# Moving the down-projection weight-block sums of the last feed-forward layer from GpSimd to VectorE

A Trainium2 kernel in raw Bass, reviewed for correctness before it was run.

## The reference

~~~python
import math
import jax, jax.numpy as jnp
from jax import lax
import numpy as np
D_MODEL = 1024
BATCH = 1
SEQ = 512
DEPTH = 2
GRID_W = 64
CTX_LEN = 256
ROPE_THETA = 10000.0
EPS = 1e-6
NEG_INF = -1e30
Q_BLOCK = 128
D_FF = 4 * D_MODEL
MLA_HEADS = 8
MLA_NOPE = 64
MLA_ROPE = 32
MLA_V = 64
MLA_Q_RANK = 256
MLA_KV_RANK = 128
MLA_SCALE = (MLA_NOPE + MLA_ROPE) ** -0.5
DIFF_HEADS = 4
DIFF_HD = 64
DIFF_SCALE = DIFF_HD ** -0.5
GQA_HEADS = 8
GQA_KV_HEADS = 2
GQA_GROUP = GQA_HEADS // GQA_KV_HEADS
GQA_HD = 64
NA_HEADS = 8
NA_HD = 64
NA_WIN_ROWS = 8
NA_WIN_COLS = 16
NA_COL_CHUNK = 16
NA_COL_BAND = NA_COL_CHUNK + NA_WIN_COLS
HEAD_SCALE = GQA_HD ** -0.5
EVEN_SPLITS = (MLA_Q_RANK, MLA_KV_RANK, MLA_ROPE,
               DIFF_HEADS * 2 * DIFF_HD, DIFF_HEADS * 2 * DIFF_HD, DIFF_HEADS * 2 * DIFF_HD)
EVEN_IN = sum(EVEN_SPLITS)
EVEN_MIX = MLA_HEADS * MLA_V + DIFF_HEADS * 2 * DIFF_HD
ODD_SPLITS = (GQA_HEADS * GQA_HD, GQA_KV_HEADS * GQA_HD, GQA_KV_HEADS * GQA_HD,
              NA_HEADS * NA_HD, NA_HEADS * NA_HD, NA_HEADS * NA_HD)
ODD_IN = sum(ODD_SPLITS)
ODD_MIX = GQA_HEADS * GQA_HD + NA_HEADS * NA_HD
kernel_name = 'hybrid_flow_backbone'
def rms_norm(x, g):
    xf = x.astype(jnp.float32)
    y = xf * lax.rsqrt(jnp.mean(xf * xf, axis=-1, keepdims=True) + EPS)
    return (y * g.astype(jnp.float32)).astype(x.dtype)
def modulate(u, shift, scale):
    return u * (1 + scale) + shift
def split_cols(p, sizes):
    return jnp.split(p, np.cumsum(sizes)[:-1].tolist(), axis=-1)
def axial_angles(seq_len, rot_dim):
    t = jnp.arange(seq_len, dtype=jnp.int32)
    row = (t // GRID_W).astype(jnp.float32)
    col = (t % GRID_W).astype(jnp.float32)
    n = rot_dim // 4
    inv = ROPE_THETA ** (-jnp.arange(n, dtype=jnp.float32) / n)
    return jnp.concatenate([row[:, None] * inv, col[:, None] * inv], axis=-1)
def apply_rope(x, ang):
    half = x.shape[-1] // 2
    shape = (1, ang.shape[0]) + (1,) * (x.ndim - 3) + (half,)
    cos = jnp.cos(ang).reshape(shape).astype(x.dtype)
    sin = jnp.sin(ang).reshape(shape).astype(x.dtype)
    x1, x2 = x[..., :half], x[..., half:]
    return jnp.concatenate([x1 * cos - x2 * sin, x2 * cos + x1 * sin], axis=-1)
def sweep_query_blocks(fn, *qs):
    b, s = qs[0].shape[:2]
    nb = s // Q_BLOCK
    blocks = tuple(jnp.moveaxis(q.reshape((b, nb, Q_BLOCK) + q.shape[2:]), 1, 0) for q in qs)
    out = lax.map(lambda a: fn(*a), blocks)
    out = jnp.moveaxis(out, 0, 1)
    return out.reshape((b, s) + out.shape[3:])
def attend_mla(q_nope, q_rope, k_nope, k_rope, v):
    s = (jnp.einsum('bqhd,bkhd->bhqk', q_nope, k_nope)
         + jnp.einsum('bqhr,bkr->bhqk', q_rope, k_rope)).astype(jnp.float32) * MLA_SCALE
    p = jax.nn.softmax(s, axis=-1).astype(v.dtype)
    return jnp.einsum('bhqk,bkhd->bqhd', p, v)
def attend_diff(q, k, v, lam):
    s = jnp.einsum('bqhmd,bkhmd->bhmqk', q, k).astype(jnp.float32) * DIFF_SCALE
    p = jax.nn.softmax(s, axis=-1)
    p = p[:, :, 0] - lam * p[:, :, 1]
    return jnp.einsum('bhqk,bkhv->bqhv', p.astype(v.dtype), v)
def attend_gqa(q, k, v):
    s = jnp.einsum('bqhgd,bkhd->bhgqk', q, k).astype(jnp.float32) * HEAD_SCALE
    p = jax.nn.softmax(s, axis=-1).astype(v.dtype)
    return jnp.einsum('bhgqk,bkhd->bqhgd', p, v)
def neighbourhood_attention(q, k, v, k_ctx, v_ctx, rpb):
    b, s, h, d = q.shape
    rows = s // GRID_W
    win_r = min(NA_WIN_ROWS, rows)
    n_chunks = GRID_W // NA_COL_CHUNK
    q_col = np.arange(GRID_W).reshape(n_chunks, NA_COL_CHUNK)
    band_start = np.clip(q_col[:, 0] - NA_WIN_COLS // 2, 0, GRID_W - NA_COL_BAND)
    key_col = band_start[:, None] + np.arange(NA_COL_BAND)
    win_start = np.clip(q_col - NA_WIN_COLS // 2, 0, GRID_W - NA_WIN_COLS)
    col_mask = ((key_col[:, None, :] >= win_start[..., None])
                & (key_col[:, None, :] < win_start[..., None] + NA_WIN_COLS))
    rel_col_idx = np.clip(key_col[:, None, :] - q_col[..., None] + NA_WIN_COLS - 1,
                          0, 2 * NA_WIN_COLS - 2)
    kg = k.reshape(b, rows, GRID_W, h, d)
    vg = v.reshape(b, rows, GRID_W, h, d)
    qg = q.reshape(b, rows, n_chunks, NA_COL_CHUNK, h, d)
    n_ctx = k_ctx.shape[1]
    def row_block(args):
        r, q_row = args
        r0 = jnp.clip(r - win_r // 2, 0, rows - win_r)
        k_band = lax.dynamic_slice_in_dim(kg, r0, win_r, axis=1)
        v_band = lax.dynamic_slice_in_dim(vg, r0, win_r, axis=1)
        k_sub = k_band[:, :, key_col]
        v_sub = v_band[:, :, key_col]
        s_loc = jnp.einsum('bjqhd,bijkhd->bhjqik', q_row, k_sub).astype(jnp.float32) * HEAD_SCALE
        rel_row = r0 + jnp.arange(win_r) - r + NA_WIN_ROWS - 1
        bias = rpb[:, rel_row[None, None, :, None], rel_col_idx[:, :, None, :]]
        s_loc = jnp.where(col_mask[:, :, None, :], s_loc + bias[None].astype(jnp.float32), NEG_INF)
        s_loc = s_loc.reshape(b, h, n_chunks, NA_COL_CHUNK, win_r * NA_COL_BAND)
        s_ctx = jnp.einsum('bjqhd,bkhd->bhjqk', q_row, k_ctx).astype(jnp.float32) * HEAD_SCALE
        p = jax.nn.softmax(jnp.concatenate([s_ctx, s_loc], axis=-1), axis=-1).astype(v.dtype)
        p_ctx = p[..., :n_ctx]
        p_loc = p[..., n_ctx:].reshape(b, h, n_chunks, NA_COL_CHUNK, win_r, NA_COL_BAND)
        return (jnp.einsum('bhjqk,bkhd->bjqhd', p_ctx, v_ctx)
                + jnp.einsum('bhjqik,bijkhd->bjqhd', p_loc, v_sub))
    out = lax.map(row_block, (jnp.arange(rows), jnp.moveaxis(qg, 1, 0)))
    return jnp.moveaxis(out, 0, 1).reshape(b, s, h, d)
def even_mixer(a_lat, a_ctx, w_in, w_out, mla_q_norm, mla_w_uq, mla_kv_norm, mla_w_ukv,
               diff_lambda, diff_subln, lam_init, ang_mla, ang_head, want_ctx):
    lp = diff_lambda.astype(jnp.float32)
    lam = jnp.exp(jnp.sum(lp[0] * lp[1])) - jnp.exp(jnp.sum(lp[2] * lp[3])) + lam_init
    def project(a, rope):
        b, t, _ = a.shape
        cq, ckv, kr, dq, dk, dv = split_cols(a @ w_in, EVEN_SPLITS)
        q = (rms_norm(cq, mla_q_norm) @ mla_w_uq).reshape(b, t, MLA_HEADS, MLA_NOPE + MLA_ROPE)
        kv = (rms_norm(ckv, mla_kv_norm) @ mla_w_ukv).reshape(b, t, MLA_HEADS, MLA_NOPE + MLA_V)
        qn, qr = q[..., :MLA_NOPE], q[..., MLA_NOPE:]
        kn, v = kv[..., :MLA_NOPE], kv[..., MLA_NOPE:]
        dq = dq.reshape(b, t, DIFF_HEADS, 2, DIFF_HD)
        dk = dk.reshape(b, t, DIFF_HEADS, 2, DIFF_HD)
        dv = dv.reshape(b, t, DIFF_HEADS, 2 * DIFF_HD)
        if rope:
            qr, kr = apply_rope(qr, ang_mla), apply_rope(kr, ang_mla)
            dq, dk = apply_rope(dq, ang_head), apply_rope(dk, ang_head)
        return qn, qr, kn, kr, v, dq, dk, dv
    def merge(o_mla, o_diff):
        b, t = o_mla.shape[:2]
        o_diff = rms_norm(o_diff, diff_subln) * (1.0 - lam_init)
        return jnp.concatenate([o_mla.reshape(b, t, -1), o_diff.reshape(b, t, -1)], axis=-1) @ w_out
    qn_c, qr_c, kn_c, kr_c, v_c, dq_c, dk_c, dv_c = project(a_ctx, False)
    qn, qr, kn, kr, v, dq, dk, dv = project(a_lat, True)
    cat = lambda u, w: jnp.concatenate([u, w], axis=1)
    kn_all, kr_all, v_all = cat(kn_c, kn), cat(kr_c, kr), cat(v_c, v)
    dk_all, dv_all = cat(dk_c, dk), cat(dv_c, dv)
    o_lat = merge(sweep_query_blocks(lambda a, b: attend_mla(a, b, kn_all, kr_all, v_all), qn, qr),
                  sweep_query_blocks(lambda a: attend_diff(a, dk_all, dv_all, lam), dq))
    o_ctx = None
    if want_ctx:
        o_ctx = merge(attend_mla(qn_c, qr_c, kn_c, kr_c, v_c), attend_diff(dq_c, dk_c, dv_c, lam))
    return o_lat, o_ctx
def odd_mixer(a_lat, a_ctx, w_in, w_out, gqa_qk_norm, na_rpb, ang_head, want_ctx):
    def project(a, rope):
        b, t, _ = a.shape
        gq, gk, gv, nq, nk, nv = split_cols(a @ w_in, ODD_SPLITS)
        gq = rms_norm(gq.reshape(b, t, GQA_KV_HEADS, GQA_GROUP, GQA_HD), gqa_qk_norm[0])
        gk = rms_norm(gk.reshape(b, t, GQA_KV_HEADS, GQA_HD), gqa_qk_norm[1])
        gv = gv.reshape(b, t, GQA_KV_HEADS, GQA_HD)
        nq = nq.reshape(b, t, NA_HEADS, NA_HD)
        nk = nk.reshape(b, t, NA_HEADS, NA_HD)
        nv = nv.reshape(b, t, NA_HEADS, NA_HD)
        if rope:
            gq, gk = apply_rope(gq, ang_head), apply_rope(gk, ang_head)
        return gq, gk, gv, nq, nk, nv
    def merge(o_gqa, o_na):
        b, t = o_gqa.shape[:2]
        return jnp.concatenate([o_gqa.reshape(b, t, -1), o_na.reshape(b, t, -1)], axis=-1) @ w_out
    gq_c, gk_c, gv_c, nq_c, nk_c, nv_c = project(a_ctx, False)
    gq, gk, gv, nq, nk, nv = project(a_lat, True)
    gk_all = jnp.concatenate([gk_c, gk], axis=1)
    gv_all = jnp.concatenate([gv_c, gv], axis=1)
    o_lat = merge(sweep_query_blocks(lambda a: attend_gqa(a, gk_all, gv_all), gq),
                  neighbourhood_attention(nq, nk, nv, nk_c, nv_c, na_rpb))
    o_ctx = None
    if want_ctx:
        o_ctx = merge(attend_gqa(gq_c, gk_c, gv_c), attend_gqa(nq_c[:, :, :, None], nk_c, nv_c))
    return o_lat, o_ctx
def channel_mixer(a, w1, w2):
    return jnp.square(jax.nn.relu(a @ w1)) @ w2
def setup_inputs(seed: int = 0) -> dict:
    key = jax.random.key(seed)
    ks = jax.random.split(key, 22)
    n_even, n_odd = (DEPTH + 1) // 2, DEPTH // 2
    f32 = jnp.float32
    nrm = lambda k, shape: jax.random.normal(k, shape, f32)
    lin = lambda k, shape, fan_in: nrm(k, shape) * fan_in ** -0.5
    gain = lambda k, shape: 1.0 + 0.02 * nrm(k, shape)
    return {
        'x': nrm(ks[0], (BATCH, SEQ, D_MODEL)),
        'c': nrm(ks[1], (BATCH, D_MODEL)),
        'ctx': nrm(ks[2], (BATCH, CTX_LEN, D_MODEL)),
        'c_ctx': nrm(ks[3], (D_MODEL,)),
        'w_ada': lin(ks[4], (DEPTH, D_MODEL, 6 * D_MODEL), D_MODEL),
        'b_ada': 0.01 * nrm(ks[5], (DEPTH, 6 * D_MODEL)),
        'norm_g': gain(ks[6], (DEPTH, 4, D_MODEL)),
        'w_ff1': lin(ks[7], (DEPTH, D_MODEL, D_FF), D_MODEL),
        'w_ff2': lin(ks[8], (DEPTH, D_FF, D_MODEL), D_FF),
        'w_in_even': lin(ks[9], (n_even, D_MODEL, EVEN_IN), D_MODEL),
        'w_out_even': lin(ks[10], (n_even, EVEN_MIX, D_MODEL), EVEN_MIX),
        'mla_q_norm': gain(ks[11], (n_even, MLA_Q_RANK)),
        'mla_w_uq': lin(ks[12], (n_even, MLA_Q_RANK, MLA_HEADS * (MLA_NOPE + MLA_ROPE)), MLA_Q_RANK),
        'mla_kv_norm': gain(ks[13], (n_even, MLA_KV_RANK)),
        'mla_w_ukv': lin(ks[14], (n_even, MLA_KV_RANK, MLA_HEADS * (MLA_NOPE + MLA_V)), MLA_KV_RANK),
        'diff_lambda': 0.1 * nrm(ks[15], (n_even, 4, DIFF_HD)),
        'diff_subln': gain(ks[16], (n_even, 2 * DIFF_HD)),
        'w_in_odd': lin(ks[17], (n_odd, D_MODEL, ODD_IN), D_MODEL),
        'w_out_odd': lin(ks[18], (n_odd, ODD_MIX, D_MODEL), ODD_MIX),
        'gqa_qk_norm': gain(ks[19], (n_odd, 2, GQA_HD)),
        'na_rpb': 0.1 * nrm(ks[20], (n_odd, NA_HEADS, 2 * NA_WIN_ROWS - 1, 2 * NA_WIN_COLS - 1)),
    }
def reference(x, c, ctx, c_ctx, w_ada, b_ada, norm_g, w_ff1, w_ff2,
              w_in_even, w_out_even, mla_q_norm, mla_w_uq, mla_kv_norm, mla_w_ukv,
              diff_lambda, diff_subln, w_in_odd, w_out_odd, gqa_qk_norm, na_rpb):
    seq = x.shape[1]
    ang_mla = axial_angles(seq, MLA_ROPE)
    ang_head = axial_angles(seq, GQA_HD)
    silu_c, silu_cc = jax.nn.silu(c), jax.nn.silu(c_ctx)
    h, hc = x, ctx
    for layer in range(DEPTH):
        want_ctx = layer < DEPTH - 1
        mod = jnp.split((silu_c @ w_ada[layer] + b_ada[layer])[:, None, :], 6, axis=-1)
        mod_c = jnp.split(silu_cc @ w_ada[layer] + b_ada[layer], 6, axis=-1)
        g = norm_g[layer]
        a_lat = modulate(rms_norm(h, g[0]), mod[0], mod[1])
        a_ctx = modulate(rms_norm(hc, g[0]), mod_c[0], mod_c[1])
        i = layer // 2
        if layer % 2 == 0:
            lam_init = 0.8 - 0.6 * math.exp(-0.3 * layer)
            o_lat, o_ctx = even_mixer(a_lat, a_ctx, w_in_even[i], w_out_even[i], mla_q_norm[i], mla_w_uq[i],
                                      mla_kv_norm[i], mla_w_ukv[i], diff_lambda[i], diff_subln[i],
                                      lam_init, ang_mla, ang_head, want_ctx)
        else:
            o_lat, o_ctx = odd_mixer(a_lat, a_ctx, w_in_odd[i], w_out_odd[i], gqa_qk_norm[i], na_rpb[i],
                                     ang_head, want_ctx)
        h = h + mod[2] * rms_norm(o_lat, g[1])
        f = channel_mixer(modulate(rms_norm(h, g[2]), mod[3], mod[4]), w_ff1[layer], w_ff2[layer])
        h = h + mod[5] * rms_norm(f, g[3])
        if want_ctx:
            hc = hc + mod_c[2] * rms_norm(o_ctx, g[1])
            fc = channel_mixer(modulate(rms_norm(hc, g[2]), mod_c[3], mod_c[4]), w_ff1[layer], w_ff2[layer])
            hc = hc + mod_c[5] * rms_norm(fc, g[3])
    return h
_drawn_inputs = setup_inputs
def setup_inputs(seed=0):
    import zlib
    import numpy as np
    out = dict(_drawn_inputs(seed))
    spreads = {}
    factors = {'b_ada': 2.724,
     'mla_q_norm': 8.0,
     'mla_kv_norm': 8.0,
     'diff_subln': 18.868,
     'gqa_qk_norm': 8.0,
     'na_rpb': 8.0}
    for name, (base, spread) in spreads.items():
        noise = np.random.default_rng([zlib.crc32(name.encode()), seed]).standard_normal(out[name].shape)
        drawn = base * np.exp(spread * noise) if base else spread * noise
        out[name] = __import__('jax').numpy.asarray(drawn.astype(out[name].dtype))
    for name, factor in factors.items():
        out[name] = (out[name] * factor).astype(out[name].dtype)
    return out
~~~

## The kernel before

This version passed the check below.

Parts that the change does not touch are left out, as marked.

~~~python
from contextlib import ExitStack
import numpy as np
import concourse.bass as bass
from concourse import mybir
F32 = mybir.dt.float32
F32R = mybir.dt.float32r
BF16 = mybir.dt.bfloat16
I32 = mybir.dt.int32
ALU = mybir.AluOpType
ACT = mybir.ActivationFunctionType
AX = mybir.AxisListType
P = 128
D = 1024
KT = D // P
SEQ, CTX = 512, 256
TOK = SEQ + CTX
NT, NTL = TOK // P, SEQ // P
DFF = 4 * D
GRID_W, ROWS = 64, 8
EPS = 1e-6
ROOT_LEAD = 0.27405555171785
ROOT_QUADS = ((-4.242050888879672, 5.265481587217275), (-0.903497811293243, 1.7068188973033844))
RSTD_GAIN = D ** 0.5 * ROOT_LEAD
UW = 256
UE = KT * UW
MLA_H, NOPE, ROPE, QH = 8, 64, 32, 96
MLA_SCALE = float(QH) ** -0.5
HEAD_SCALE = 0.125
LAM_INIT = 0.8 - 0.6
CHUNKS, CC, BAND = 4, 16, 32
BAND_START = [min(max(CC * j - 8, 0), GRID_W - BAND) for j in range(CHUNKS)]
EVEN_STARTS = [0, 256, 416, 672, 928, 1184, 1440, 1696]
ODD_STARTS = [UW * u for u in (3, 4, 2, 5, 6)]
ODD_KINDS = ["gq", "gq", "nq", "nq", "gkv", "nk", "nk", "nv", "nv"]
ODD_PART = [0, 1, 0, 1, 0, 0, 1, 0, 1]
FF_CHUNKS = DFF // (2 * UW)
ADA_FIRST, ADA_EARLY = 8, 12
EARLY_OF_UNIT = [2, 2, 1, 1, 1, 1, 2, 2]
C_G, C_B, C_C, C_QG, C_KG, C_SUB, C_END = 0, 64, 160, 176, 178, 179, 180
K_ID, K_ONE, K_SEL, K_END = 0, 128, 256, 258
T_CH, T_SH, T_CM, T_SM, T_END = 0, 32, 96, 112, 144
N_DIFF, N_EVEN = 24, 72
# ... lines 43 to 59 left out
def build(nc, x, ctx, cols, rows, consts, tables, na_bias, w_ada, w_ada_t, w_ff1, w_ff2, w_in_even,
# ... lines 61 to 63 left out
    N_GQA, N_ODD = 32, len(rounds)
    N_GROUPS = N_GQA // 2 + N_ODD - N_GQA
# ... lines 66 to 87 left out
    with ExitStack() as stack:
        sem = lambda name: stack.enter_context(nc.semaphore(name))
# ... lines 90 to 96 left out
        KB = 1024
# ... lines 98 to 100 left out
        H = at[0]
        h = place("h", [P, NT, D], F32)
        dq2 = place("dq2", [P, 8, TOK], F32R, H)
        A = at[0]
        ahi = place("ahi", [P, KT, TOK], F32R)
        alo = place("alo", [P, KT, TOK], F32R)
        B = at[0]
        xn = place("xn", [P, NT, D], F32)
        C = at[0]
# ... lines 110 to 151 left out
        G = at[0]
# ... lines 153 to 224 left out
        ps = stack.enter_context(nc.psum_tensor("ps", [P, 8 * 512], F32))
# ... lines 226 to 392 left out
        G_QR = G_IN0 + 8 * NT
        G_V = G_QR + NT
# ... lines 395 to 400 left out
        G_END = G_OUT1 + 2 * NTL
        S_DIFF = 2 * N_DIFF
        S_TOTAL = S_DIFF + N_EVEN - N_DIFF
        V_TOTAL = N_DIFF + (N_EVEN - N_DIFF) // 2
# ... lines 405 to 439 left out
        NORM_READY = {"pre00": 0, "pre01": 3, "pre10": 6, "pre11": 8}
        QUARTERED = {W_OUT0: 0, W_OUT0 + 3: 1, W_FF0: 2, W_FF0 + 1: 3, W_IN1: 4, W_IN1 + 1: 5,
                     W_OUT1: 6, W_OUT1 + 3: 7, W_FF1: 8}
        OUT0_ORDER, OUT1_ORDER = (4, 5, 6, 7, 0, 1, 2, 3), tuple(range(KT))
        XN = {"pre00": 0, "pre01": 6, "pre10": 12, "pre11": 18}
        RES = {"00": 0, "01": 6, "10": 12, "11": 16}
        TS = {"pre00": 0, "pre01": 16, "pre10": 32, "pre11": 48}
        PRODUCTS_END = {"pre01": G_IN1, "pre11": G_END}
        POST = {"in0": 0, "qr": 6, "in1": 7}
# ... lines 449 to 453 left out
        LAST_GATE = {"pre01": ("gate00", 1, 1), "pre11": ("gate10", 0, 1)}
        TURNED_EARLY = {"pre01": 2, "pre11": 2}
        F1_LAST, F2_LAST = 32, 16 * NT
        SEVEN = (1, 2, 3, 7, 5, 6, 4)
        WEIGHT_BLOCKS = ("b11", "b21", "b22", "t3", "t1", "t2", "t4")
        TOKEN_BLOCKS = ("a11", "a12", "s4", "s3", "s1", "s2", "a22")
        TOKEN_ORDER = ("a11", "s3", "a12", "a22", "s1", "s2", "s4")
        TOKEN_ORDER_LAST = ("a11", "a21", "a12", "a22")
        WEIGHT_ORDER_LAST = ("b11", "b21", "b12", "b22")
        def up_raw(c, half):
            return loads_ff1 + (4 * c - 2 if c else 0) + half
        def down_raw(c, half):
            return loads_ff1 + (4 * c + 4 if c < 7 else 30) + half
        def raw_value(r):
            return 16 * (r // 2 - 3)
        def up_slot(half):
            return (W_FF1 + half) % 2
        def weight_count(c, name):
            return 7 * c + (WEIGHT_ORDER_LAST if c == 7 else WEIGHT_BLOCKS).index(name) + 1
        def token_count(c, name):
# ... lines 474 to 476 left out
        def token_slot(name):
            return TOKEN_BLOCKS.index("s3" if name == "a21" else name)
        def weight_block(name):
            half = 0 if name[2] == "1" else 1
            src = raw[down_raw(0, half) % 2][:, :, :].rearrange("p k n -> p (k n)").rearrange("p (k n) -> p k n", n=512)
# ... lines 482 to 570 left out
        def _(sp):
# ... lines 572 to 587 left out
            def ff_load(layer, kind, chunk, half, r, unit_before):
                if unit_before is not None:
                    sp.wait_ge(s_lo, unit_before + 1)
                src = (w_ff1 if kind == 1 else w_ff2)[layer][bass.ds(chunk * 2 + half, 1), :, :].rearrange("c p n -> p (c n)")
                sp.dma_start(raw[r % 2][:, :, :].rearrange("p k n -> p (k n)"), src).then_inc(s_raw[r % 2], 16)
            def band_moves():
                sp.wait_ge(s_gf, G_OUT1)
# ... lines 595 to 646 left out
            def straight(r0, r1):
                for r in range(r0, r1):
# ... lines 649 to 659 left out
                    if kind == "bias":
                        dst = dst.rearrange("p k n -> p (k n)")
                    sp.dma_start(dst, src).then_inc(s_raw[r % 2], 16)
            def ada_load(i, after_weights=False):
                if after_weights:
# ... lines 665 to 667 left out
                src = w_ada_t[bass.ds(i, 1), :, :].rearrange("c p n -> p (c n)")
                sp.dma_start(raw[1][:, :, :].rearrange("p k n -> p (k n)"), src).then_inc(s_raw[1], 16)
            def ff_with_modulation(r0, w0):
                ff_load(0, 1, 0, 0, r0, w0 - 2)
# ... lines 672 to 685 left out
            def ff_by_blocks(r0, w0):
                def load(kind, c, half):
                    r = (up_raw if kind == 1 else down_raw)(c, half)
                    src = (w_ff1 if kind == 1 else w_ff2)[1][2 * c + half]
                    sp.dma_start(raw[r % 2][:, :, :].rearrange("p k n -> p (k n)"), src).then_inc(s_raw[r % 2], 16)
                def blocks_taken(c, half):
                    sp.wait_ge(s_blo, weight_count(c, ("b21", "b22")[half]))
                    sp.wait_ge(s_wsum, 4 * c + (4, 3)[half])
                for half in range(2):
                    sp.wait_ge(s_lo, w0 - 1 + half)
# ... lines 696 to 734 left out
        def wait_raw(eng, r):
            if r < 8:
                eng.wait_ge(s_first[r], 16)
            else:
                eng.wait_ge(s_raw[r % 2], 16 * (r // 2 - 3))
        def raw_slot(r):
            return first_raw[r % 7] if r < 8 else raw[r % 2]
        @block.tensor
        def _(pe):
# ... lines 744 to 1089 left out
            def ff_by_blocks(w0):
# ... lines 1091 to 1100 left out
                def product(c, j):
                    pe.wait_ge(s_vlo, token_count(c, TOKEN_BLOCKS[j]))
                    pe.wait_ge(s_blo, weight_count(c, WEIGHT_BLOCKS[j]))
                    slot = (7 * c + j) % 4
                    for t in range(2):
# ... lines 1106 to 1113 left out
                def last_down():
                    pe.wait_ge(s_vlo, token_count(7, "a22"))
                    for i, (t, half) in enumerate(last_halves(NTL)):
                        g = F2_LAST + 98 + i
                        if i in (0, 2):
                            pe.wait_ge(s_blo, weight_count(7, ("b21", "b22")[half]))
                        pe.wait_ge(s_f2f, g - 3)
                        a = slice(P * (t % 2), P * (t % 2) + P)
# ... lines 1122 to 1479 left out
        def _(act):
            ac = [0]
            def split_hi(w, dyn=0, dyn_end=0, dyn_raw=0):
                r = raw_of_unit[w]
                act.wait_ge(s_raw[r % 2], 16 * (r // 2 - 3) + dyn_raw)
                if w >= 2:
                    end, value = unit_end(w - 2)
                    act.wait_ge(end, value + dyn_end)
                act.activation(whi[w % 2][:, :, :], raw[r % 2][:, :, :], ACT.Copy).then_inc(s_hi, 1)
            def split_hi_quarter(w, j):
                r = raw_of_unit[w]
                if j == 0:
                    act.wait_ge(s_raw[r % 2], 16 * (r // 2 - 3))
                    if w not in (W_FF0, W_FF1):
                        act.wait_ge(*unit_end(w - 2))
# ... lines 1495 to 1497 left out
            def split_hi_part(w, j):
                r = raw_of_unit[w]
                if j == 0:
                    act.wait_ge(s_raw[r % 2], 16 * (r // 2 - 3))
                    if w >= 2:
                        act.wait_ge(*unit_end(w - 2))
# ... lines 1504 to 1526 left out
            def norm_entry(pre, w, extra, last=None):
# ... lines 1528 to 1530 left out
                def second_unit(i):
                    if pre == "pre01":
                        if i == 1:
                            split_hi_quarter(w + 1, 3)
                    elif i in (1, 2, 3, 4) and (pre != "pre11" or i < 4):
                        split_hi_part(w + 1, i - 1 if pre != "pre11" else i)
                split_groups(pre, 0, at_step)
# ... lines 1538 to 1580 left out
            def ff_boundary(layer, f2_last):
# ... lines 1582 to 1597 left out
                quarter = lambda j: lambda: split_hi_quarter(W_IN1, j)
                second = lambda j: lambda: split_hi_quarter(W_IN1 + 1, j)
                norm_entry(pre, W_IN1, {1: [quarter(1)], 3: [quarter(2)], 4: [last_tile], 5: [quarter(3)],
                                        6: [second(0)], 7: [second(1)], 8: [second(2), second(3)]})
            def copy_group(name):
                n = tg_index[name]
# ... lines 1604 to 1618 left out
                if bias is not None:
                    ins = act.activation(dst, src, ACT.Identity, bias=bias, scale=scale)
                elif scale is not None:
                    ins = act.activation(dst, src, ACT.Copy, scale=scale)
                else:
# ... lines 1624 to 1651 left out
            def side_copy(job):
# ... lines 1653 to 1655 left out
                if kind == "qr":
                    a_ = span(t)
                    act.activation(qr_hi[:, a, a_], bank(7, a_.stop - a_.start), ACT.Copy,
                                   scale=MLA_SCALE).then_inc(s_jobh, 1)
                elif kind == "dif":
                    a_ = span(t)
                    act.activation(dif_hi[:, a, a_], bank(7, a_.stop - a_.start), ACT.Copy,
# ... lines 1663 to 1671 left out
            def input_projection(layer, w0, g):
                n_units = 8 if layer == 0 else 9
                groups_of = inproj0 if layer == 0 else inproj1
                for u in range(n_units):
# ... lines 1676 to 1686 left out
                    for t in range(NT if layer == 0 else in1_tiles[u]):
# ... lines 1688 to 1700 left out
                        else:
                            kind = ODD_KINDS[u]
                            if kind == "gkv":
# ... lines 1704 to 1706 left out
                                act.activation(gv[:, t, :], src[:, P:UW], ACT.Copy).then_inc(s_gf, 1)
                            elif kind in turned_spans:
                                spans = turned_spans[kind]
                                e = 2 * ODD_PART[u] + t // len(spans)
# ... lines 1711 to 1923 left out
            def ff_by_blocks():
                def up_hi(c, half):
                    w, r, slot = W_FF1 + 2 * c + half, up_raw(c, half), up_slot(half)
                    act.wait_ge(s_raw[r % 2], raw_value(r))
                    act.wait_ge(s_f1, F1_LAST + 4 * c - 2 + 2 * half)
                    act.activation(whi[slot][:, :, :], raw[r % 2][:, :, :], ACT.Copy).then_inc(s_hi, 1)
# ... lines 1930 to 1947 left out
                def weight_part(c, name):
                    n = weight_count(c, name) - 1
                    if name[0] == "b":
                        r = down_raw(c, int(name[2]) - 1)
                        act.wait_ge(s_raw[r % 2], raw_value(r))
                    else:
                        act.wait_ge(s_wsum, 4 * c + ("t3", "t1", "t2", "t4").index(name) + 1)
                    if n >= 4:
                        act.wait_ge(s_f2, product_end((n - 4) // 7, (n - 4) % 7))
# ... lines 1957 to 1959 left out
                for c in range(-1, 7):
# ... lines 1961 to 1966 left out
                    if c >= 0:
                        for name in ("b22", "t3", "t1", "t2"):
                            weight_part(c, name)
                    hidden(c + 1, 1)
                    token_part(c + 1, "a11")
                    if c >= 0:
                        weight_part(c, "t4")
                    token_part(c + 1, "s3" if c < 6 else "a21")
                    if c < 6:
                        up_hi(c + 2, 0)
                    hidden(c + 1, 2)
                    weight_part(c + 1, "b11")
                    weight_part(c + 1, "b21")
                hidden(7, 3)
                token_part(7, "a12")
                token_part(7, "a22")
                weight_part(7, "b12")
                weight_part(7, "b22")
                for half in range(2):
                    copy_group(("gate11", 0, half))
# ... lines 1987 to 2032 left out
            output_projection(1, W_OUT1, G_OUT1)
            ff_by_blocks()
        @block.gpsimd
        def _(pool):
            def zero_rows(par):
                pool.memset(slots[par][ROPE:64, 1, :, :].bitcast(F32), 0.0).then_inc(s_zero, 1)
                pool.wait_ge(s_zero, par + 1)
            links = [0]
            def link(ins):
                links[0] += 1
                ins.then_inc(s_pool, 1)
                pool.wait_ge(s_pool, links[0])
            def normalize_first(ready, tiles_):
                pool.wait_ge(s_rstd, NORM_READY["pre00"] + ready)
                for t in tiles_:
                    pool.tensor_scalar(h[:, t, :], h[:, t, :], norm_rstd[:, 8 + t:9 + t], 1.0,
                                       ALU.mult, ALU.mult).then_inc(s_xn, 1)
            normalize_first(1, (0, 1))
            normalize_first(2, (2,))
            pool.wait_ge(s_xn, NTL)
            normalize_first(3, (4, 5))
            pool.wait_ge(s_g, G_QR)
            pool.wait_ge(s_lo, W_OUT0)
            pool.wait_ge(s_ada, 4 * ADA_EARLY)
            zero_rows(0)
            for i in range(N_EVEN):
                pool.wait_ge(s_ri, i + 1)
                n = P * len(even_ktiles(evens[i][2]))
                if i < N_DIFF:
                    a, b = even_probs(i)
                    link(pool.tensor_scalar(b[:, 0:n], b[:, 0:n], ratio[:, i % 4:i % 4 + 1], 1.0, ALU.mult, ALU.mult))
                    pool.tensor_tensor(a[:, 0:n], a[:, 0:n], b[:, 0:n], ALU.add).then_inc(s_pn, 1)
                else:
                    part, c = even_probs(i)[0][:, 0:n], first_score(i) % 4
                    pool.tensor_scalar(part, part, rinv[:, c:c + 1], 1.0, ALU.mult, ALU.mult).then_inc(s_pn, 1)
                if i == N_DIFF:
                    pool.wait_ge(s_s, S_DIFF)
                    pool.wait_ge(s_pn, i + 1)
                    zero_rows(1)
            for i in range(N_ODD):
                pool.wait_ge(s_i1, i + 1)
                for m, part in enumerate(odd_probs(i)):
                    c = 2 * (i % 4) + m
                    last = pool.tensor_scalar(part, part, rinv1[:, c:c + 1], 1.0, ALU.mult, ALU.mult)
                last.then_inc(s_n1, 1)
            def weight_sums(c):
                for half in range(2):
                    r = down_raw(c, half)
                    pool.wait_ge(s_raw[r % 2], raw_value(r))
                first, second = weight_sum[0][:, :, :], weight_sum[1][:, :, :]
                if c:
                    pool.wait_ge(s_blo, weight_count(c - 1, "t2"))
                pool.tensor_tensor(second, weight_block("b22"), weight_block("b12"), ALU.subtract).then_inc(s_wsum, 1)
                if c:
                    pool.wait_ge(s_blo, weight_count(c - 1, "t4"))
                pool.tensor_tensor(first, weight_block("b12"), weight_block("b11"), ALU.subtract).then_inc(s_wsum, 1)
                pool.wait_ge(s_blo, weight_count(c, "t3"))
                pool.wait_ge(s_wsum, 4 * c + 2)
                pool.tensor_tensor(second, weight_block("b22"), first, ALU.subtract).then_inc(s_wsum, 1)
                pool.wait_ge(s_blo, weight_count(c, "t1"))
                pool.wait_ge(s_wsum, 4 * c + 3)
                pool.tensor_tensor(first, second, weight_block("b21"), ALU.subtract).then_inc(s_wsum, 1)
            for c in range(7):
                weight_sums(c)
        @block.vector
        def _(dve):
            vc = [0]
            posts = [0]
            def link(ins):
                note(ins)
                dve.wait_ge(s_vc, vc[0])
            def note(ins):
                vc[0] += 1
                ins.then_inc(s_vc, 1)
            def split_lo(w, dyn=0):
                dve.wait_ge(s_hi, w + 1 + dyn)
                r = raw_of_unit[w]
                dve.tensor_tensor(wlo[w % 2][:, :, :], raw[r % 2][:, :, :], whi[w % 2][:, :, :].bitcast(F32),
                                  ALU.subtract).then_inc(s_lo, 1)
            def split_lo_quarter(w, j):
                dve.wait_ge(s_hi_part, 3 * QUARTERED[w] + j + 1) if j < 3 else dve.wait_ge(s_hi, w + 1)
                if w == W_FF0 and j == 0:
                    dve.wait_ge(*unit_end(w - 2))
                r = raw_of_unit[w]
                part = slice(2 * j, 2 * j + 2)
                hi, lo = weight_parts(w)
                ins = dve.tensor_tensor(lo[:, part, :], raw[r % 2][:, part, :], hi[:, part, :].bitcast(F32), ALU.subtract)
                ins.then_inc(s_lo_part, 1) if j < 3 else ins.then_inc(s_lo, 1)
            def split_lo_part(w, j):
                dve.wait_ge(s_hi, w + 1)
                r = raw_of_unit[w]
                part = slice(2 * j, 2 * j + 2)
                ins = dve.tensor_tensor(wlo[w % 2][:, part, :], raw[r % 2][:, part, :],
                                        whi[w % 2][:, part, :].bitcast(F32), ALU.subtract)
                if j == 3:
                    ins.then_inc(s_lo, 1)
            def inverse_root(c0, n, dst):
                v, a, y, f = chv[:, c0:c0 + n], cha[:, c0:c0 + n], chy[:, c0:c0 + n], dst[:, c0:c0 + n]
                (p0, q0), (p1, q1) = ROOT_QUADS
                link(dve.tensor_scalar(y.bitcast(I32), v.bitcast(I32), -0.5, float(0x5f3759df), ALU.mult, ALU.add))
                if n <= 2:
                    for c in range(c0, c0 + n):
                        note(dve.scalar_tensor_tensor(out=cha[:, c:c + 1], in0=chy[:, c:c + 1], scalar=chv[:, c:c + 1],
                                                      in1=chy[:, c:c + 1], op0=ALU.mult, op1=ALU.mult))
                    dve.wait_ge(s_vc, vc[0])
                else:
                    link(dve.tensor_tensor(a, y, y, ALU.mult))
                    link(dve.tensor_tensor(a, a, v, ALU.mult))
                note(dve.scalar_tensor_tensor(out=f, in0=a, scalar=p0, in1=a, op0=ALU.add, op1=ALU.mult))
# ... lines 2142 to 2166 left out
            def copy_group(name):
# ... lines 2168 to 2171 left out
                if is_split_group(name):
# ... lines 2173 to 2175 left out
                    if stacked:
                        dve.scalar_tensor_tensor(out=hi[64:P], in0=src[0:64], scalar=scale, in1=hi[0:64].bitcast(F32),
                                                 op0=ALU.mult, op1=ALU.subtract)
                        ins = dve.scalar_tensor_tensor(out=other[0:64], in0=src[64:P], scalar=scale,
                                                       in1=other[64:P].bitcast(F32), op0=ALU.mult, op1=ALU.subtract)
                    elif scale is None:
                        ins = dve.tensor_tensor(other, src, hi.bitcast(F32), ALU.subtract)
                    else:
                        ins = dve.scalar_tensor_tensor(out=other, in0=src, scalar=scale, in1=hi.bitcast(F32),
                                                       op0=ALU.mult, op1=ALU.subtract)
                    ins.then_inc(s_tgd, 1)
                    return
                dst, scale, bias = group_out(name)
                src = group_in(name, dst)
                if bias is not None:
                    ins = dve.tensor_scalar(dst, src, scale, bias, ALU.mult, ALU.add)
                elif scale is not None:
                    ins = dve.tensor_scalar(dst, src, scale, None, ALU.mult)
                else:
                    ins = dve.tensor_copy(dst, src)
                ins.then_inc(s_tgd, 1)
            def group_lo(tag, k, s):
# ... lines 2198 to 2200 left out
                dve.tensor_tensor(alo[:, k, a], tmp[:, n % 4, 0:a.stop - a.start],
                                  ahi[:, k, a].bitcast(F32), ALU.subtract).then_inc(s_tlo, 1)
            def split_groups(tag, s, at_step=None):
                early = TURNED_EARLY.get(tag, 0) if s == 0 else 0
# ... lines 2205 to 2238 left out
            def norm_entry(pre, w, extra):
# ... lines 2240 to 2242 left out
                def second_unit(i):
                    if pre == "pre01":
                        if i in (0, 1, 4, 5):
                            split_lo_quarter(w + 1, (0, 1, 4, 5).index(i))
                    elif i in (5, 6, 7, 8):
                        split_lo_part(w + 1, i - 5)
                split_groups(pre, 0, at_step)
# ... lines 2250 to 2325 left out
            def ff_boundary(layer, f2_last, add, gate_copies):
# ... lines 2327 to 2371 left out
                quarter = lambda j: lambda: split_lo_quarter(W_IN1, j)
                second = lambda j: lambda: split_lo_quarter(W_IN1 + 1, j)
                norm_entry(pre, W_IN1, {2: [quarter(1)], 4: [quarter(2)], 5: [quarter(3)],
                                        6: [second(0)], 7: [second(1)], 8: [second(2)], 9: [second(3)]})
                whole(5)
                post_root(post, 4, 2)
# ... lines 2378 to 2506 left out
            def side_lo(job):
# ... lines 2508 to 2511 left out
                if kind == "dif":
                    dve.scalar_tensor_tensor(out=dif_lo[:, a, a_], in0=src, scalar=subc[:, 0:1],
                                             in1=dif_hi[:, a, a_].bitcast(F32), op0=ALU.mult,
                                             op1=ALU.subtract).then_inc(s_jobf, 1)
                    return
                if kind == "qr":
                    dve.scalar_tensor_tensor(out=qr_lo[:, a, a_], in0=src, scalar=MLA_SCALE,
                                             in1=qr_hi[:, a, a_].bitcast(F32), op0=ALU.mult,
                                             op1=ALU.subtract).then_inc(s_jobf, 1)
                    return
                part, scale = (0, MLA_SCALE) if kind == "pq" else (2, 1.0)
                for m in range(2):
                    rows_ = head_rows(m, "nope")
                    last = dve.scalar_tensor_tensor(out=slots[a % 2][rows_, m, part + 1, a_], in0=src[rows_], scalar=scale,
                                                    in1=slots[a % 2][rows_, m, part, a_].bitcast(F32), op0=ALU.mult,
                                                    op1=ALU.subtract)
                last.then_inc(s_jobf, 1)
            def even_attention():
# ... lines 2530 to 2559 left out
                def output_lo(i):
# ... lines 2561 to 2564 left out
                    dve.tensor_tensor(mla_lo[:, p, cols_], bank(6, P), mla_hi[:, p, cols_].bitcast(F32),
                                      ALU.subtract).then_inc(s_oe, 1)
                def diff_norm(t):
                    o4 = odiff[:, t, :].rearrange("p (b c) -> p b c", c=P)
# ... lines 2569 to 2605 left out
            def odd_attention():
# ... lines 2607 to 2634 left out
                def output_lo(v):
                    dve.wait_ge(s_h1, v + 1)
                    hi, shape = odd_output(v, 0)
                    dve.tensor_tensor(odd_output(v, 1)[0], odd_output_bank(v, shape), hi.bitcast(F32),
                                      ALU.subtract).then_inc(s_l1, 1)
                last = N_ODD - 1
                for i in range(last):
# ... lines 2642 to 2681 left out
            def ff(layer):
# ... lines 2683 to 2686 left out
                def hidden(m, dyn):
# ... lines 2688 to 2693 left out
                    dve.tensor_tensor(ulo[:, m % 8, 0:width], rsq[:, m % 2, 0:width],
                                      uhi[:, m % 8, 0:width].bitcast(F32), ALU.subtract).then_inc(s_ulo, 1)
                def modulation_step(i, piece, dyn, dst):
                    if piece == 0:
                        dve.wait_ge(s_raw[1], 16 * (raw_of_adat[ADA_EARLY + i] // 2 - 3) + dyn * 64)
                    dve.wait_ge(s_ada, 4 * (ADA_EARLY + i) + piece + dyn * 16)
                    modulation_product(1, piece, dst, ada_junk).then_inc(s_ada, 1)
# ... lines 2701 to 2737 left out
                    step(2, i, 2)
                    step(3, i, 2)
                    if layer == 0:
                        dve.wait_ge(s_ada, 4 * (ADA_EARLY + 12) + i * 32)
                        dve.tensor_copy(modsf[:, bass.ds(i * 32 + 96, 32)], ada_acc[:, :]).then_inc(s_mcopy, 1)
                split_lo(w0 + 31)
                if layer == 0:
                    dve.wait_ge(s_mcopy, 3)
                    modulation(40, 96)
                    link(scale_columns(1, 0))
                    link(scale_columns(1, 1))
                    link(gate_columns(1, 0))
                    link(gate_columns(1, 1))
                    gate_columns(0, 1).then_inc(s_mod, 1)
                    dve.wait_ge(s_mod, 2)
                dve.wait_ge(s_f1, f1b + 32)
                gate_diagonals(f"gate{layer}1", layer, 1)
                def gate_copies():
                    for s in streams[layer]:
                        for half in range(2):
                            copy_group((f"gate{layer}1", s, half))
                    wait_groups_before(dve, tg_index[f"gate{layer}1", streams[layer][-1], 1] + 1)
                def add(t, half):
                    g = f2b + 7 * per + last_halves(nt).index((t, half))
                    dve.wait_ge(s_f2, g + 1)
                    dve.wait_ge(s_f2f, f2b + 6 * per + half * nt + t + 1)
                    dst = xn[:, t, 512 * half:512 * half + 512]
                    dve.tensor_tensor(dst, dst, bank(g % 4), ALU.add).then_inc(s_f2f, 1)
                ff_boundary(layer, f2b + 7 * per, add, gate_copies)
            def ff_by_blocks():
                def up_lo(c, half):
                    r, slot = up_raw(c, half), up_slot(half)
                    dve.wait_ge(s_hi, W_FF1 + 2 * c + half + 1)
                    dve.tensor_tensor(wlo[slot][:, :, :], raw[r % 2][:, :, :], whi[slot][:, :, :].bitcast(F32),
                                      ALU.subtract).then_inc(s_lo, 1)
                def token_part(c, name):
                    j = token_slot(name)
                    dve.wait_ge(s_vhi, token_count(c, name))
                    dve.tensor_tensor(token_lo[j], token_block(name), token_hi[j].bitcast(F32),
                                      ALU.subtract).then_inc(s_vlo, 1)
                def weight_part(c, name):
                    n = weight_count(c, name) - 1
                    dve.wait_ge(s_bhi, n + 1)
                    dve.tensor_tensor(ring_lo[n % 4][:, :, :], weight_source(name), ring_hi[n % 4][:, :, :].bitcast(F32),
                                      ALU.subtract).then_inc(s_blo, 1)
                def token_sum_of(c, name):
                    block_ = lambda x: token_block(x)
                    if name == "s3":
                        dve.wait_ge(s_rsq, F1_LAST + 4 * c + 2)
                        if c:
                            dve.wait_ge(s_vlo, token_count(c - 1, "s3"))
                        ins = dve.tensor_tensor(block_("s3"), block_("a11"), block_("a21"), ALU.subtract)
                    elif name == "s1":
                        dve.wait_ge(s_rsq, F1_LAST + 4 * c + 4)
                        dve.wait_ge(s_vsum, 4 * c + 1)
                        ins = dve.tensor_tensor(block_("s1"), block_("a21"), block_("a22"), ALU.add)
                    elif name == "s2":
                        dve.wait_ge(s_vsum, 4 * c + 2)
                        dve.wait_ge(s_vlo, token_count(c, "a11"))
                        ins = dve.tensor_tensor(block_("s2"), block_("s1"), block_("a11"), ALU.subtract)
                    else:
                        dve.wait_ge(s_vsum, 4 * c + 3)
                        dve.wait_ge(s_vlo, token_count(c, "a12"))
                        ins = dve.tensor_tensor(block_("s4"), block_("a12"), block_("s2"), ALU.subtract)
                    ins.then_inc(s_vsum, 1)
                def take(c, j):
                    g = F2_LAST + 14 * c + 2 * j
                    dve.wait_ge(s_f2, g + 2)
                    src = ps[:, 512 * (g % 4):512 * (g % 4) + 1024].rearrange("p (t n) -> p t n", t=2)
                    dst = product_sum(SEVEN[j])
                    if c == 0:
                        dve.tensor_copy(dst, src).then_inc(s_f2f, 2)
                    else:
                        dve.wait_ge(s_f2f, g - 12)
                        dve.tensor_tensor(dst, dst, src, ALU.add).then_inc(s_f2f, 2)
                def combine(dst, x, y, op, after):
                    dve.wait_ge(s_comb, after)
                    dve.tensor_tensor(product_sum(dst), product_sum(x), product_sum(y), op).then_inc(s_comb, 1)
                for c in range(-1, 7):
                    if c >= 0:
                        up_lo(c + 1, 1)
                        if c:
                            take(c - 1, 6)
                        token_part(c, "a12")
                        token_sum_of(c, "s1")
                        token_part(c, "a22")
                        token_sum_of(c, "s2")
                        token_part(c, "s1")
                        token_sum_of(c, "s4")
                        token_part(c, "s2")
                        token_part(c, "s4")
                        take(c, 0)
                        weight_part(c, "b22")
                        weight_part(c, "t3")
                        take(c, 1)
                        weight_part(c, "t1")
                        weight_part(c, "t2")
                    if c < 6:
                        token_sum_of(c + 1, "s3")
                    token_part(c + 1, "a11")
                    if c >= 0:
                        take(c, 2)
                        weight_part(c, "t4")
                        take(c, 3)
                    token_part(c + 1, "s3" if c < 6 else "a21")
                    if c < 6:
                        up_lo(c + 2, 0)
                    if c >= 0:
                        take(c, 4)
                        take(c, 5)
                    weight_part(c + 1, "b11")
                    weight_part(c + 1, "b21")
                dve.wait_ge(s_f2f, product_end(6, 5))
                combine(2, 2, 1, ALU.add, 0)
                combine(6, 6, 1, ALU.add, 0)
                combine(3, 3, 6, ALU.add, 2)
                combine(7, 7, 6, ALU.add, 2)
                combine(3, 3, 5, ALU.add, 3)
                combine(5, 5, 7, ALU.add, 4)
                token_part(7, "a12")
                token_part(7, "a22")
                take(6, 6)
                weight_part(7, "b12")
                weight_part(7, "b22")
                dve.wait_ge(s_f2f, product_end(6, 6))
                combine(4, 7, 4, ALU.subtract, 4)
                dve.wait_ge(s_f1, F1_LAST + 32)
                gate_diagonals("gate11", 1, 1)
                def gate_copies():
                    for half in range(2):
                        copy_group(("gate11", 0, half))
                    wait_groups_before(dve, tg_index["gate11", 0, 1] + 1)
                def add(t, half):
                    g = F2_LAST + 98 + last_halves(NTL).index((t, half))
                    dve.wait_ge(s_f2, g + 1)
                    dve.wait_ge(s_comb, 7)
                    dst = xn[:, t, 512 * half:512 * half + 512]
                    dve.tensor_tensor(dst, dst, bank(g % 4), ALU.add).then_inc(s_f2f, 1)
                ff_boundary(1, F2_LAST + 98, add, gate_copies)
            dve.wait_ge(s_small, 64)
            lam4 = rowv[:, 0:256].rearrange("p (a b c) -> p a b c", a=2, b=2)
            prod = lam_prod[:, :].rearrange("p (a c) -> p a c", a=2)
# ... lines 2880 to 2890 left out
            dve.wait_ge(s_ac, 2)
            link(dve.tensor_tensor(neglam[:, :], lamt[:, 1:2], lamt[:, 0:1], ALU.subtract))
            link(dve.tensor_scalar(neglam[:, :], neglam[:, :], -LAM_INIT, None, ALU.add))
            link(dve.tensor_scalar(subc[:, :], colv[:, C_SUB:C_SUB + 1], 1.0 - LAM_INIT, None, ALU.mult))
# ... lines 2895 to 2918 left out
            def first_lo(k, s):
# ... lines 2920 to 2922 left out
                dve.tensor_tensor(alo[:, k, a], tmp[:, n % 4, 0:a.stop - a.start],
                                  ahi[:, k, a].bitcast(F32), ALU.subtract).then_inc(s_tlo, 1)
            def opening():
                pre_root("pre00", 0)
# ... lines 2927 to 3005 left out
def kernel(**inputs):
# ... lines 3007 to 3037 left out
    for name, v in arrays.items():
        v = np.ascontiguousarray(v)
        feeds[f"in_{name}"] = v
        args.append(nc.dram_tensor(f"in_{name}", v.shape, mybir.dt.from_np(v.dtype), kind="ExternalInput").ap())
    args.append(nc.dram_tensor("out_h", (1, SEQ, D), F32, kind="ExternalOutput").ap())
# ... lines 3043 to 3045 left out
~~~

## The change

The block-wise feed-forward of layer 1 needs four weight combinations per chunk (t3, t1, t2, t4), built from the raw quarter blocks into two reused `weight_sum` buffers. The change takes this work off GpSimd and issues each sum on VectorE, between the low-part splits that read the same buffers. VectorE program order then replaces the `s_blo` waits that kept GpSimd from overwriting a sum too early. `s_wsum` keeps its order and count, so ScalarE and the load queue need no change.

~~~diff
--- before.py
+++ after.py
@@ -2074,27 +2074,8 @@
                 for m, part in enumerate(odd_probs(i)):
                     c = 2 * (i % 4) + m
                     last = pool.tensor_scalar(part, part, rinv1[:, c:c + 1], 1.0, ALU.mult, ALU.mult)
                 last.then_inc(s_n1, 1)
-            def weight_sums(c):
-                for half in range(2):
-                    r = down_raw(c, half)
-                    pool.wait_ge(s_raw[r % 2], raw_value(r))
-                first, second = weight_sum[0][:, :, :], weight_sum[1][:, :, :]
-                if c:
-                    pool.wait_ge(s_blo, weight_count(c - 1, "t2"))
-                pool.tensor_tensor(second, weight_block("b22"), weight_block("b12"), ALU.subtract).then_inc(s_wsum, 1)
-                if c:
-                    pool.wait_ge(s_blo, weight_count(c - 1, "t4"))
-                pool.tensor_tensor(first, weight_block("b12"), weight_block("b11"), ALU.subtract).then_inc(s_wsum, 1)
-                pool.wait_ge(s_blo, weight_count(c, "t3"))
-                pool.wait_ge(s_wsum, 4 * c + 2)
-                pool.tensor_tensor(second, weight_block("b22"), first, ALU.subtract).then_inc(s_wsum, 1)
-                pool.wait_ge(s_blo, weight_count(c, "t1"))
-                pool.wait_ge(s_wsum, 4 * c + 3)
-                pool.tensor_tensor(first, second, weight_block("b21"), ALU.subtract).then_inc(s_wsum, 1)
-            for c in range(7):
-                weight_sums(c)
         @block.vector
         def _(dve):
             vc = [0]
             posts = [0]
@@ -2779,8 +2760,24 @@
                     n = weight_count(c, name) - 1
                     dve.wait_ge(s_bhi, n + 1)
                     dve.tensor_tensor(ring_lo[n % 4][:, :, :], weight_source(name), ring_hi[n % 4][:, :, :].bitcast(F32),
                                       ALU.subtract).then_inc(s_blo, 1)
+                def weight_sum_of(c, name):
+                    first, second = weight_sum[0][:, :, :], weight_sum[1][:, :, :]
+                    if name == "t3":
+                        for half in range(2):
+                            r = down_raw(c, half)
+                            dve.wait_ge(s_raw[r % 2], raw_value(r))
+                        ins = dve.tensor_tensor(second, weight_block("b22"), weight_block("b12"), ALU.subtract)
+                    elif name == "t1":
+                        ins = dve.tensor_tensor(first, weight_block("b12"), weight_block("b11"), ALU.subtract)
+                    elif name == "t2":
+                        dve.wait_ge(s_wsum, 4 * c + 2)
+                        ins = dve.tensor_tensor(second, weight_block("b22"), first, ALU.subtract)
+                    else:
+                        dve.wait_ge(s_wsum, 4 * c + 3)
+                        ins = dve.tensor_tensor(first, second, weight_block("b21"), ALU.subtract)
+                    ins.then_inc(s_wsum, 1)
                 def token_sum_of(c, name):
                     block_ = lambda x: token_block(x)
                     if name == "s3":
                         dve.wait_ge(s_rsq, F1_LAST + 4 * c + 2)
@@ -2826,12 +2823,16 @@
                         token_sum_of(c, "s4")
                         token_part(c, "s2")
                         token_part(c, "s4")
                         take(c, 0)
+                        weight_sum_of(c, "t3")
+                        weight_sum_of(c, "t1")
                         weight_part(c, "b22")
                         weight_part(c, "t3")
+                        weight_sum_of(c, "t2")
                         take(c, 1)
                         weight_part(c, "t1")
+                        weight_sum_of(c, "t4")
                         weight_part(c, "t2")
                     if c < 6:
                         token_sum_of(c + 1, "s3")
                     token_part(c + 1, "a11")
~~~

## The check

The check is the build for the chip, then a run in the instruction-level simulator with its race detector on. The run must end, and the outputs must be finite and agree with the reference within bounds. The ways it can end:

A. it passes
B. a data race: two accesses to the same memory (SBUF, PSUM or DRAM) that nothing orders, a PSUM bank conflict among them
C. a semaphore race: a wait that different increments can meet, or an increment or clear that is not ordered with a wait and can change what the wait sees
D. deadlock or hang: instructions wait on each other for ever, whether the build finds the cycle, the simulator stops, or the run times out
E. NaN or inf turns up in an output or on the way
F. wrong values: finite, but they differ from the reference by more than the check allows
G. a read of memory that was never written or still holds another tile's data, or an access out of bounds
H. the build refuses the kernel: no space, an operand or instruction that the hardware rules do not allow, or a check of the builder such as low-precision accumulation
I. the chip stops the program with an error

## The review, before the run

**Reuse of the two sum buffers (highest risk).** t3 and t2 share `second`; t1 and t4 share `first`. The GpSimd code waited on `s_blo` before each overwrite, and those waits are gone.
- **t2 over t3.** ScalarE reads t3 and raises `s_bhi`. VectorE's `weight_part(c, "t3")` waits `s_bhi >= n + 1`, and `weight_sum_of(c, "t2")` follows it, so the ScalarE read is ordered. VectorE's own read of t3 directly precedes the write, with no semaphore between.
- **t4 over t1.** The shape is the same behind `weight_part(c, "t1")`. The t2 sum's read of `first` is covered by `s_wsum >= 4c+3`.
- **t3(c) over t2(c-1).** `product(c-1, 5)` waits for that `s_blo`, and `take(c-1, 5)` waits for that product, all before iteration c.
- **t1(c) over t4(c-1).** The same chain runs through `take(c-1, 6)`, which VectorE issues early in iteration c.

**Bare write-after-read on VectorE.** This place deserves the least trust: t2 behind `weight_part` t3, and t4 behind `weight_part` t1. The version that passed already has the pattern. `combine(3, 3, 5, ALU.add, 3)` is the fifth combine and reads `product_sum(5)`. The next, `combine(5, 5, 7, ALU.add, 4)`, writes `product_sum(5)` after waiting only for four. The Trainium skill's VectorE page warns about same-engine read-after-write, which is the opposite hazard.

**Read-after-write on VectorE.**
- t2 reads `first` after `s_wsum >= 4c+2`.
- t4 reads `second` after `s_wsum >= 4c+3`.
- The low splits of t3, t1, t2 and t4 wait for `s_bhi`. ScalarE raises it only after `s_wsum` reaches 4c+1, 4c+2, 4c+3 and 4c+4 respectively.

**Counts.** VectorE issues t3, t1, t2, t4, the order ScalarE indexes. Sums run for c = 0..6, giving 28 increments as before. VectorE is now the only incrementer.

**Raw weight slots.** t3 waits for both down halves on `s_raw`, and the later sums follow in program order. A slot is reloaded after `blocks_taken`.
- Half 0 needs `s_blo` for b21 and `s_wsum` 4c+4. This covers b11 in t1 and b21 in t4.
- Half 1 needs `s_blo` for b22 and `s_wsum` 4c+3. This covers b12 and b22 in t3, t1 and t2.

The reload cannot pass the `s_raw` wait, because it needs sums issued after that wait.

**Deadlock.**
- Before t3(c), VectorE needs `up_hi(c+1, 1)`, the high parts of a12, a22, s1, s2 and s4, `take(c-1, 6)` and `take(c, 0)`.
- None of those ScalarE items appears in the shown part of ScalarE's loop from `("b22", "t3", "t1", "t2")` onward. They must therefore sit in the omitted lines ahead of it, before ScalarE waits for `s_wsum`.
- `product(c, 0)` needs a11 and b11, both split in the previous trip.
- down(c, 1) is loaded once `up_lo(c+1, 1)` has run, and that call opens VectorE's trip.
- ScalarE's t1 and t2 need products (c, 0) and (c, 1). Neither product depends on t3 or a later sum of that chunk.
- `up_lo(c+2, 0)` needs a load gated by `s_wsum` 4c+4. t4 is issued earlier in the same trip.
- For c = 6, down(7, 0) needs 28, reached before `weight_part(7, "b11")`.

**GpSimd after the removal.** Its stream ends with the odd-attention normalisation, which raises `s_n1`. Its only removed output is `s_wsum`, now supplied by VectorE. The first sum runs later than before, after `take(0, 0)` and with the same raw-load waits, so any earlier tenant of `weight_sum` is at least as well ordered.

**Shapes, dtypes, names and numerics.** VectorE already reads these views through `weight_source` as fp32. All operands start at partition 0, so two SBUF inputs share a quadrant. `weight_sum`, `weight_block`, `down_raw` and `raw_value` come from the enclosing build scope. The subtractions and their operand order are identical. Every buffer is written before it is read.

Chances: A 93%, B 3%, C 0.5%, D 1.5%, E 0.3%, F 0.7%, G 0.4%, H 0.5%, I 0.1%.

Forecast: A

## The result

The version failed with a data race.

~~~text
RaceCondition: Single-core race (core 0)
WRITE(weight_sum1_148) without proper synchronization with prior op READ(weight_sum1_148) which is DVE instruction #1580, but this WRITE is only synchronized with DVE instructions through #1578.
Prior Instruction I-16071 : DVE TensorTensor wait:S[weight_block_hi_done]>=4 out=[dt.float32r@ring_lo3_146_set:[[1024, 128], [1, 1024]]] in=[dt.float32@weight_sum1_148_set:[[1024, 128], [1, 1024]], dt.float32@ring_hi3_142_set:[[1024, 128], [1, 1024]]] op=AluOpType.subtract  update:S[weight_block_lo_done]++1
Current Instruction I-16073 : DVE TensorTensor wait:S[weight_blocks_summed]>=2 out=[dt.float32@weight_sum1_148_set:[[1024, 128], [1, 1024]]] in=[dt.float32@raw0_49_set+1024:[[2048, 128], [1, 1024]], dt.float32@weight_sum0_147_set:[[1024, 128], [1, 1024]]] op=AluOpType.subtract  update:S[weight_blocks_summed]++1
~~~

## The repair

A later version passed the same check. Against the failing version:

~~~diff
--- before.py
+++ after.py
@@ -2757,18 +2757,22 @@
                     dve.tensor_tensor(token_lo[j], token_block(name), token_hi[j].bitcast(F32),
                                       ALU.subtract).then_inc(s_vlo, 1)
                 def weight_part(c, name):
                     n = weight_count(c, name) - 1
                     dve.wait_ge(s_bhi, n + 1)
                     dve.tensor_tensor(ring_lo[n % 4][:, :, :], weight_source(name), ring_hi[n % 4][:, :, :].bitcast(F32),
                                       ALU.subtract).then_inc(s_blo, 1)
                 def weight_sum_of(c, name):
                     first, second = weight_sum[0][:, :, :], weight_sum[1][:, :, :]
+                    if name in ("t2", "t4"):
+                        dve.wait_ge(s_blo, weight_count(c, "t3" if name == "t2" else "t1"))
+                    elif c:
+                        dve.wait_ge(s_blo, weight_count(c - 1, "t2" if name == "t3" else "t4"))
                     if name == "t3":
                         for half in range(2):
                             r = down_raw(c, half)
                             dve.wait_ge(s_raw[r % 2], raw_value(r))
                         ins = dve.tensor_tensor(second, weight_block("b22"), weight_block("b12"), ALU.subtract)
                     elif name == "t1":
                         ins = dve.tensor_tensor(first, weight_block("b12"), weight_block("b11"), ALU.subtract)
                     elif name == "t2":
                         dve.wait_ge(s_wsum, 4 * c + 2)
~~~

## Why

**The fault.** Two neighbouring lines of the new VectorE order cause it:

`weight_part(c, "t3")`
`weight_sum_of(c, "t2")`

The first reads `weight_sum[1]`, where the t3 sum lies, to make its low part. The second overwrites the same buffer: `ins = dve.tensor_tensor(second, weight_block("b22"), first, ALU.subtract)`. The only wait between that read and the write is `dve.wait_ge(s_wsum, 4 * c + 2)`. It concerns the t1 sum in `first`, and says nothing about the reader of `second`.

The GpSimd code had the wait that concerned the reader: `pool.wait_ge(s_blo, weight_count(c, "t3"))`. The move deleted it and left program order on one engine in its place. The race detector does not accept program order there.

**The message, counted out.** The trip is c = 0.
- The prior instruction waits `weight_block_hi_done` >= 4. That fits `n + 1` with `weight_count(0, "t3")` = 4, so n = 3, and its output is `ring_lo3`.
- The current instruction waits `weight_blocks_summed` >= 2, which is 4 * 0 + 2.
- In code order come the t3 sum, the t1 sum, the b22 low split, the t3 low split and the t2 sum. If the t3 low split is #1580, the b22 low split is #1579 and the t1 sum is #1578.
- The second increment of `s_wsum` comes from the t1 sum, hence "only synchronized with DVE instructions through #1578". The reader at #1580 lies two instructions beyond what the wait proves.

The t3 low split raises `s_blo` when it completes, but VectorE does not wait for that value before the write.

**The repair.** For t2 the curing line is `dve.wait_ge(s_blo, weight_count(c, "t3" if name == "t2" else "t1"))`. At c = 0 it waits for `s_blo` >= 4, and the fourth increment is raised by the reader itself. This is a real completion order, so it cures the race and does not only silence the check. It cannot block on itself: b11, b21, b22 and t3 all stand earlier in VectorE's program.

For t4 the same line closes a second gap of the same form. The t4 sum overwrites `first` right after `weight_part(c, "t1")`, and `s_wsum` >= 4c+3 proves the sums only through t2, which comes before that low split. The run stopped earlier, so whether the detector would report it was not seen.

The `elif c:` branch orders t3 behind the previous chunk's t2 low split, and t1 behind its t4 low split. The printed code already chains these. `product` waits for `s_blo` of WEIGHT_BLOCKS[5] and [6], and `take(c - 1, 5)` and `take(c - 1, 6)` wait for the products before the new sums. The message has nothing to do with this branch. A repair without it was not run.

**What is not settled.** The version that passed holds a similar bare overwrite. `combine(3, 3, 5, ALU.add, 3)` is the fifth combine and reads `product_sum(5)`. The sixth, `combine(5, 5, 7, ALU.add, 4)`, writes it after waiting for four. The sixth also reads its own destination, while the t2 sum does not read `second`. Whether that difference is why the detector let it pass is not shown.

## On a chip

Nothing shown proves harm on a chip. The Trainium skill's VectorE page says the flush after an operation is no data-visibility fence, but its measured same-engine failures are stale reads after a write, not a write overtaking an earlier instruction's read. Since the PSUM page calls VectorE's queue strict FIFO, this overwrite may well be harmless there, but no page says so.

## The review in hindsight

The review found the exact place and then chose another letter. It wrote "This place deserves the least trust: t2 behind `weight_part` t3", and had already noted "with no semaphore between".

The step that went wrong is "The version that passed already has the pattern." It took one tolerated case, the fifth and sixth combines, as strong evidence that the detector would accept this bare write after a read on VectorE. It did not check that the two cases match: `combine(5, 5, 7, ALU.add, 4)` reads its own destination, and the t2 sum does not.

Two printed places pointed the other way. `token_sum_of` has VectorE wait for its own low split before it overwrites the s3 block: `dve.wait_ge(s_vlo, token_count(c - 1, "s3"))`. The deleted `pool.wait_ge(s_blo, weight_count(c, "t3"))` also named the missing order.

Calling the skill's warning "the opposite hazard" was accurate, but that does not make this hazard safe for the check. The review's chain through `take` for the reuse across chunks agrees with the printed code.

## What to carry to other kernels

When work moves onto the engine that also reads its output, keep every wait that guarded reuse of the buffer. In this run, the detector did not accept VectorE program order alone as ordering the t3 read before the next instruction's write. For each overwrite, name every reader and the semaphore that reader raises, and compare the wait's value with that reader's place in the count. One unflagged neighbour that looks alike does not show that the checker accepts the form.
